# A change to a kernel

A Trainium2 kernel in Tile. Each change is traced through the code before it is run; then its result is given, and at the end why.

## The inputs

From the reference program:

~~~python
D_MODEL = 2048
BATCH = 1
SEQ = 256
DEPTH = 1
CHUNK = 64
Q_BLOCK = 128
ROPE_THETA = 500000.0
EPS = 1e-6
NEG_INF = -1e30
N_BRANCHES = 2
MLA_HEADS = 8
MLA_NOPE = 128
MLA_ROPE = 64
MLA_V = 128
MLA_Q_RANK = 512
MLA_KV_RANK = 256
DSA_HEADS = 8
DSA_KV_HEADS = 2
DSA_GROUP = DSA_HEADS // DSA_KV_HEADS
DSA_HEAD_DIM = 128
DSA_ROT = DSA_HEAD_DIM // 4
IDX_HEADS = 16
IDX_DIM = 64
IDX_ROT = IDX_DIM // 4
DSA_TOPK_MAX = 256
PEER_HEADS = 8
PEER_N_KEYS = 128
PEER_N_EXPERTS = PEER_N_KEYS * PEER_N_KEYS
PEER_KEY_DIM = 128
PEER_TOPK = 16
PEER_TOKEN_BLOCK = 128
IN_SIZES = (
    MLA_Q_RANK,
    MLA_KV_RANK,
    MLA_ROPE,
    DSA_HEADS * DSA_HEAD_DIM,
    DSA_KV_HEADS * DSA_HEAD_DIM,
    DSA_KV_HEADS * DSA_HEAD_DIM,
    IDX_HEADS * IDX_DIM,
    IDX_DIM,
    IDX_HEADS,
    N_BRANCHES * D_MODEL,
)
IN_WIDTH = sum(IN_SIZES)
D_MIX = D_MODEL
MLSTM_WIDTH = D_MIX // 2
MLSTM_HEADS = 4
MLSTM_HEAD_DIM = MLSTM_WIDTH // MLSTM_HEADS
MLSTM_CHUNK = 128
CONV_WIDTH = 4
def setup_inputs(seed=0):
    out = dict(first_inputs(seed))
    for name, value in second_inputs(seed + 1).items():
        if name != "x":
            out[name + "_2"] = value
    return out
def setup_inputs(seed=0):
    import zlib
    import numpy as np
    out = dict(_drawn_inputs(seed))
    spreads = {}
    factors = {}
    for name, (base, spread) in spreads.items():
        noise = np.random.default_rng([zlib.crc32(name.encode()), seed]).standard_normal(out[name].shape)
        drawn = base * np.exp(spread * noise) if base else spread * noise
        out[name] = __import__('jax').numpy.asarray(drawn.astype(out[name].dtype))
    for name, factor in factors.items():
        out[name] = (out[name] * factor).astype(out[name].dtype)
    return out
~~~

## The kernel

This version passes the check below. Parts that the changes do not touch are left out, as marked.

~~~python
from contextlib import ExitStack
import numpy as np
import concourse.bass as bass
import concourse.tile as tile
from concourse import mybir
dt = mybir.dt
F32, F32R, F16, U32, I32 = dt.float32, dt.float32r, dt.float16, dt.uint32, dt.int32
AF = mybir.ActivationFunctionType
OP = mybir.AluOpType
AX = mybir.AxisListType
P = 128
T = 256
TB = 2
D = 2048
KD = D // P
EPS = 1e-6
LOW = -3.0e38
SOON = 800
class Halves:
    def __init__(self, tiles, h):
        self.tiles, self.h = tiles, h
    def __getitem__(self, at):
        i, a = divmod(at[1].start, self.h)
        return self.tiles[i][at[0], a:a + at[1].stop - at[1].start]
class Ctx:
    def __init__(self, ctx, tc):
        self.tc, self.nc = tc, tc.nc
        nc = self.nc
        pool = lambda name, bufs, **kw: ctx.enter_context(tc.tile_pool(name=name, bufs=bufs, **kw))
        self.const = pool("const", 1)
# ... lines 31 to 36 stand in the diff
        nc.gpsimd.memset(self.pad3.tile([P, 112], F32, name="pad"), 0.0)
        self.ps = pool("psum", 2, space=bass.MemoryType.PSUM)
        it = self.const.tile([P, P], F32, name="iota_f")
        nc.gpsimd.iota(it, pattern=[[1, P]], base=0, channel_multiplier=-1,
                       allow_small_or_imprecise_dtypes=True)
        self.diff = it
        self.ident = self.const.tile([P, P], F32, name="ident")
        nc.vector.tensor_scalar(self.ident, it, 0.0, None, op0=OP.is_equal)
        self.iota = self.const.tile([P, P], F16, name="iota_h")
        nc.gpsimd.iota(self.iota, pattern=[[1, P]], base=0, channel_multiplier=0,
                       allow_small_or_imprecise_dtypes=True)
        self.half_pi = self.const.tile([P, 1], F32, name="half_pi")
        nc.vector.memset(self.half_pi, float(np.pi / 2))
        self.x = self.state.tile([P, TB, D], F32, name="x")
        self.sq = self.small.tile([P, TB, 4], F32, name="x_sq")
        self.sq2 = self.small.tile([P, TB, 4], F32, name="x_sq2")
        self.twice, self.first, self.normed, self.done, self.fused = False, {}, {}, set(), {}
        self.bg = []
        self.late = []
# ... lines 56 to 58 left out
        self.lo = [None, None]
# ... lines 60 to 66 left out
    def load_x(self, src, tb):
        for c in range(4):
            cc = slice(c * 512, (c + 1) * 512)
            self.nc.sync.dma_start(self.x[:, tb, cc], src[tb * P:(tb + 1) * P, cc])
            self.square(self.x[:, tb, cc], self.sq[:, tb, c:c + 1])
    def square(self, src, dst):
        junk = self.ps.tile([P, 512], F32, name="ps_u", bufs=2)
        self.nc.scalar.activation(junk, src, AF.Square, accum_out=dst)
    def add_x(self, tb, c, ps, last=True):
        xx = self.x[:, tb, c * 512:(c + 1) * 512]
        self.nc.vector.tensor_tensor(xx, xx, ps, op=OP.add)
        if last:
            self.square(xx, self.sq[:, tb, c:c + 1])
    def sum_sq(self, tb, sq):
        ss = self.small.tile([P, 1], F32, name="ss", bufs=4)
        self.nc.vector.tensor_reduce(ss, sq[:, tb], AX.X, OP.add)
        return ss
    def gain(self, g, pool, tag, bufs):
        gb = pool.tile([P, D], F32, name="gain", tag=tag, bufs=bufs)
        self.nc.gpsimd.dma_start(gb, bass.AP(tensor=g.tensor, offset=g.offset, ap=[[0, P], [1, D]]))
        return gb
    def normed_cols(self, tb, c):
        if tb not in self.normed:
            self.normed[tb] = self.wp.tile([P, D], F32, name="normed", tag="big", bufs=2)
        return self.normed[tb][:, c * 512:(c + 1) * 512]
    def ahead(self, eng, tb, c, gb):
        cc = slice(c * 512, (c + 1) * 512)
        eng.tensor_tensor(self.normed_cols(tb, c), self.x[:, tb, cc], gb[:, cc], op=OP.mult)
        self.done.add((tb, c))
    def norm_begin(self, tb):
        v = self.nc.vector
        ss = self.sum_sq(tb, self.sq)
        if self.twice:
            s2 = self.sum_sq(tb, self.sq2)
            e = self.small.tile([P, 1], F32, name="rs_e", bufs=2)
            v.tensor_scalar(e, ss, EPS / D, EPS * EPS, op0=OP.mult, op1=OP.add)
            rs = self.rsqrt(s2, 1.0 / D, e)
            self.first[tb] = ss
        else:
            rs = self.rsqrt(ss, 1.0 / D)
        for c in range(4):
# ... lines 108 to 111 left out
            elif (tb, c) not in self.done:
                v.tensor_scalar(n, self.x[:, tb, cc], rs, None, op0=OP.mult)
            elif c % 2:
                self.nc.scalar.activation(n, n, AF.Copy, scale=rs)
            else:
                v.tensor_scalar(n, n, rs, None, op0=OP.mult)
            self.done.discard((tb, c))
    def step(self, n):
        self.credit = min(self.credit, 0.0) + n
        idle = 0
        while self.credit > 0 and idle < len(self.bg):
            lane = self.bg.pop(0)
            try:
                with self.behind(self.lo[0]), self.behind(self.lo[1]):
# ... lines 126 to 131 left out
    def pin(self, lane):
        while True:
            while self.hold:
                yield 0
            with self.behind(self.lo[0]), self.behind(self.lo[1]):
                took = next(lane, None)
            if took is None:
                return
            yield took
    def lane(self):
        chain = []
        def run():
            while True:
                while not chain:
                    yield 0
                x = chain.pop(0)
                if x is None:
                    return
                yield from x
        self.bg.append(run())
        return chain
    def drain(self):
        while self.bg:
            self.credit = 0.0
# ... lines 156 to 170 stand in the diff
            nc.scalar.copy(hi[i], raw[i])
        for i in range(2):
            m = max(0, min(h, (2 - i) * h - pool))
            if m < h:
                self.lo[1] = nc.gpsimd.tensor_tensor(lo[i][:, m:], raw[i][:, m:], hi[i][:, m:].bitcast(F32), op=OP.subtract)
            if m:
                self.lo[0] = nc.vector.tensor_tensor(lo[i][:, :m], raw[i][:, :m], hi[i][:, :m].bitcast(F32), op=OP.subtract)
        return Halves(hi, h), Halves(lo, h)
    def products(self, items, left, half=None):
        def mm(out, w, h, start, stop):
            a, b = (w, h) if left else (h, w)
            self.last_mm = self.nc.tensor.matmul(out, lhsT=a, rhs=b, start=start, stop=stop)
        for i, (out, w, h, start, stop) in enumerate(items):
            mm(out, w[0], h[0], start, False)
            mm(out, w[0], h[1], False, False)
            if half and 4 * i >= 3 * len(items):
                half()
# ... lines 188 to 193 stand in the diff
        self.products([(ps[tb], (cut(wh, j), cut(wl, j)), (hh[:, k, tt(tb)], hl[:, k, tt(tb)]), k == first, k == last)
                       for j, k in enumerate(ks) for tb in tbs], False, half)
    def lead_products(self, ps, tiles, hh, hl, kg, n):
        for tb in range(TB):
            for i, (wh, wl) in enumerate(tiles):
                self.row_products(ps, wh, wl, hh, hl, range(i * kg, (i + 1) * kg), n, (tb,))
    def lead_cols(self, src, hh, hl, dst):
        tiles = [self.weights(src[i], pool=(2048, 1024)[i]) for i in range(2)]
        ps = [self.ps.tile([P, T], F32, name="ps_u", bufs=2) for _ in range(TB)]
        self.lead_products(ps, tiles, hh, hl, 8, T)
        pt = self.ps.tile([P, 2, T], F32, name="ps_g", bufs=2)
        for tb in range(TB):
            r = self.two.tile([P, T], F32, name="lead", tag="two_a", bufs=2)
            self.nc.scalar.copy(r, ps[tb])
            for i in range(2):
                self.nc.tensor.transpose(pt[:, i, tb * P:(tb + 1) * P], r[:, i * P:(i + 1) * P], self.ident)
        for i in range(2):
            dst(i, pt[:, i])
    def split(self, hi, lo, src):
        self.nc.scalar.copy(hi, src)
        return self.nc.vector.tensor_tensor(lo, src, hi.bitcast(F32), op=OP.subtract)
    def rstd(self, src, n, name):
        nc = self.nc
        junk = self.ps.tile([P, 512], F32, name="ps_u", bufs=2)
        ss = self.small.tile([P, 1], F32, name=name, tag="rs", bufs=2)
        nc.scalar.activation(junk[:, :n], src, AF.Square, accum_out=ss)
# ... lines 220 to 226 stand in the diff
        v.tensor_scalar(m, m, -0.5, None, op0=OP.mult)
        for _ in range(3):
            v.scalar_tensor_tensor(q, r, m, r, op0=OP.mult, op1=OP.mult)
            self.last = v.scalar_tensor_tensor(r, q, 1.5, r, op0=OP.add, op1=OP.mult)
# ... lines 231 to 241 stand in the diff
                for c in range(4):
                    ps = self.ps.tile([P, 4, P], F32, name="ps_v", bufs=4)
                    for j in range(4):
                        self.nc.tensor.transpose(ps[:, j], n[:, (4 * c + j) * P:(4 * c + j + 1) * P], self.ident)
                    kk = slice(4 * c, 4 * c + 4)
                    split = self.split(hh[:, kk, tt], hl[:, kk, tt], ps)
        if self.twice:
            def scale():
                for tb in range(TB):
                    with self.behind(split):
                        r = self.rsqrt(self.first[tb], 1.0 / D)
                    for c in range(4):
                        o = self.x[:, tb, c * 512:(c + 1) * 512]
                        with self.behind(split):
                            self.nc.vector.tensor_scalar(o, o, r, None, op0=OP.mult)
                        yield 0.4
            self.bg.append(scale())
            self.twice = False
        return hh, hl
# ... lines 261 to 268 stand in the diff
GS = 2.0 ** 15
def peer(K, wq, keys, u, v, g_out, g_next=None, dst=None, later=None):
    nc, ctx = K.nc, ExitStack()
    nq = wq.shape[0]
    split_heads = nq == NH
# ... lines 274 to 284 stand in the diff
    idx = rp.tile([P, TB, 2 * NH, SEL], U32, name="idx")
    def top16(vals, idx, s):
        nc.vector.max(vals[:, 0:8], s)
        nc.vector.max_index(idx[:, 0:8], vals[:, 0:8], s)
        nc.vector.match_replace(s, vals[:, 0:8], s, LOW)
        nc.vector.max(vals[:, 8:16], s)
        nc.vector.max_index(idx[:, 8:16], vals[:, 8:16], s)
    def first_tops(S, hp):
        for tb in range(TB):
            top16(vals[:, tb, hp], idx[:, tb, hp], S[:, tb])
            yield 1.0
    def cols(ps, w):
        K.products([(ps, [p[:, k * P:(k + 1) * P] for p in w], (hh[:, k], hl[:, k]), k == 0, k == KD - 1)
                    for k in range(KD)], True)
    chain = K.lane()
    def scores(q, qt):
        halves = 2 if split_heads else 1
        sp = [K.ps.tile([P, TB, P], F32, name="ps_g", bufs=2) for _ in range(halves)]
        for tb in range(TB):
            tt = slice(tb * P, (tb + 1) * P)
            if split_heads:
                for h in range(2):
                    nc.tensor.matmul(sp[h][:, tb], lhsT=qt[h * 64:(h + 1) * 64, tt],
                                     rhs=kt[h * 64:(h + 1) * 64, q], start=True, stop=True)
            else:
                nc.tensor.matmul(sp[0][:, tb], lhsT=qt[:, tt], rhs=kt[:, q % 2], start=True, stop=True)
        for h in range(halves):
            S = rp.tile([P, TB, P], F32, name="scores", bufs=2)
            nc.scalar.copy(S, sp[h])
            chain.append(first_tops(S, halves * q + h))
    def query(q, ps):
        qt = rp.tile([P, T], F32, name="qT", bufs=2)
        nc.scalar.copy(qt, ps)
        scores(q, qt)
    K.lead_cols(wq, hh, hl, query)
    K.step(3.0 if split_heads else 2.0)
    for q in range(2, nq):
        w = K.weights(wq[q], pool=QP)
        ps = K.ps.tile([P, T], F32, name="ps_u", bufs=2)
# ... lines 324 to 329 stand in the diff
    def routing(tb):
        v3, i3 = vals[:, tb], idx[:, tb]
        idf = i3.bitcast(F32)
        nc.vector.tensor_copy(idf, i3)
        v4 = v3.rearrange("p (h two) k -> p h two k", two=2)
        i4 = idf.rearrange("p (h two) k -> p h two k", two=2)
        cand = K.wp.tile([P, NH, NC], F32, name="cand", tag="big", bufs=2)
        o = 0
        for a0, n, m in RECTS:
            B = [P, NH, n, m]
            nc.vector.tensor_tensor(cand[:, :, o:o + n * m].rearrange("p h (a b) -> p h a b", a=n),
                                    v4[:, :, 0, a0:a0 + n, None].to_broadcast(B),
                                    v4[:, :, 1, None, 0:m].to_broadcast(B), op=OP.add)
            o += n * m
        yield 1.1
        tv = rp.tile([P, NH, SEL], F32, name="tv")
        ti = rp.tile([P, NH, SEL], U32, name="ti")
        for h in range(NH):
            top16(tv[:, h], ti[:, h], cand[:, h])
            yield 0.7
        new = lambda name, d=F32: rp.tile([P, NH, SEL], d, name=name)
        dif = new("dif")
        nc.vector.tensor_tensor(dif, tv, tv[:, :, 0:1].to_broadcast([P, NH, SEL]), op=OP.subtract)
        nc.scalar.activation(dif, dif, AF.Exp)
        p_, m1, ms, m3 = new("pos"), new("m1"), new("ms"), new("m3")
        pu, su, au = tv.bitcast(U32), ti, ms.bitcast(U32)
# ... lines 356 to 370 left out
        sm = rp.tile([P, NH], F32, name="sm")
        v.tensor_reduce(sm, dif, AX.X, OP.add)
        v.reciprocal(sm, sm)
        G = dif
# ... lines 375 to 377 left out
        for half, pf in enumerate((p_, m1)):
            oh = K.wp.tile([P, NH, SEL, SEL], F32, name="oh", tag="big", bufs=2)
# ... lines 380 to 386 left out
        idx2 = rp.tile([P, 2, HK], F32, name="idx2")
# ... lines 388 to 390 left out
        ps = K.ps.tile([P, 4, P], F32, name="ps_g", bufs=2)
# ... lines 392 to 395 left out
        nc.scalar.copy(i1T[:, tt], ps[:, 0])
        nc.scalar.copy(i2T[:, tt], ps[:, 1])
        nc.scalar.activation(gh[:, tt], ps[:, 2], AF.Copy, scale=GS)
        v.scalar_tensor_tensor(gl[:, tt], ps[:, 2], GS, gh[:, tt], op0=OP.mult, op1=OP.subtract)
        ready[tb] = True
        yield 0.5
    NJ = 64
    TG = 8
    st = {}
    def gates(r, on_pool):
        def prepare(t0):
            oh1 = K.two.tile([P, TG, P], F16, name="oh1", tag="two_a", bufs=2)
            for t in range(TG):
                e = nc.gpsimd if t < on_pool else nc.vector
                one = e.tensor_scalar(oh1[:, t], K.iota, i1T[:, t0 + t:t0 + t + 1], None, op0=OP.is_equal)
                if t < on_pool:
                    K.lo[1] = one
            oh2 = rp.tile([P, TG, NJ], F16, name="oh2", bufs=2)
            b2 = lambda a: a[:, t0:t0 + TG, None].to_broadcast([P, TG, NJ])
            nc.vector.tensor_tensor(oh2, K.iota[:, None, r * NJ:(r + 1) * NJ].to_broadcast([P, TG, NJ]),
                                    b2(i2T), op=OP.is_equal)
# ... lines 417 to 423 stand in the diff
            for t in range(TG):
                nc.tensor.matmul(ps[:, t], lhsT=oh1[:, t], rhs=rh[:, t], start=True, stop=False)
                nc.tensor.matmul(ps[:, t], lhsT=oh1[:, t], rhs=rl[:, t], start=False, stop=True)
            for q in range(4):
                nd = min(max(st["done"] - 16 * q, 0), 16)
                src = lambda a, b: ps[:, :, 16 * q + a:16 * q + b].rearrange("p t j -> p j t")
                dst = lambda a, b: st["A"][q][:, a:b, t0:t0 + TG]
                if nd:
                    nc.vector.scalar_tensor_tensor(dst(0, nd), src(0, nd), 1.0 / GS, dst(0, nd),
                                                   op0=OP.mult, op1=OP.mult)
                if nd < 16:
                    nc.scalar.activation(dst(nd, 16), src(nd, 16), AF.Copy, scale=1.0 / GS)
            st["groups"] = t0 // TG + 1
        last = None
        for t0 in range(0, T, TG):
            while not ready[t0 // P]:
                if last:
                    use(*last)
# ... lines 442 to 448 stand in the diff
            last = (t0,) + new
        use(*last)
        yield 0.9
    chain += [routing(0), routing(1), None]
    for r in range(2):
        st.update(done=0, groups=0, A=[rp.tile([P, 16, T], F32, name="acts", tag="acts", bufs=4) for _ in range(4)])
# ... lines 455 to 475 stand in the diff
        if later is not None:
            K.bg.append(K.pin(later(rp)))
            later = None
        K.hold = False
        end = r == 1
        ext = {}
        for dh in range(2):
            acc = [[K.ps.tile([P, 512], F32, name="ps_v", bufs=4) for _ in range(2)] for _ in range(TB)]
            def tile_v(jp):
                a = st["A"][jp // 8][:, (2 * jp) % 16:(2 * jp) % 16 + 2]
                ch = K.two.tile([P, 2, T], F32R, name="coef_hi", tag="two_a", bufs=2)
                cl = K.two.tile([P, 2, T], F32R, name="coef_lo", tag="two_b", bufs=2)
                K.split(ch, cl, a)
                wh, wl = K.weights(v[dh, r * NJ // 2 + jp])
                def mm(tbs, cs):
                    at = lambda jj, c: slice(jj * 1024 + c * 512, jj * 1024 + (c + 1) * 512)
                    tt = lambda tb: slice(tb * P, (tb + 1) * P)
                    K.products([(acc[tb][c], (wh[:, at(jj, c)], wl[:, at(jj, c)]), (ch[:, jj, tt(tb)], cl[:, jj, tt(tb)]),
                                 jp == 0 and jj == 0, jp == NJ // 2 - 1 and jj == 1)
                                for jj in range(2) for tb in tbs for c in cs], False)
# ... lines 496 to 508 left out
            def first_half():
                ext["g"] = K.gain(g_out, rp, "acts", 4)
                if dst is None:
                    ext["g2"] = K.gain(g_next, rp, "acts", 4)
                    ext["sum"] = rp.tile([P, TB, 1024], F32, name="sum", tag="acts", bufs=4)
# ... lines 514 to 523 left out
            for jp in range(NJ // 2 - tail):
                tile_v(jp)(range(TB), range(2))
                K.step(2.0)
                if pair and jp == 25:
# ... lines 528 to 531 left out
            mms = [tile_v(jp) for jp in range(NJ // 2 - tail, NJ // 2)]
            K.last = None
            for tb in range(TB):
                after = K.last_mm if pair and tb else None
# ... lines 536 to 545 left out
                if pair and dst is not None:
                    rs = K.rsqrt(K.sum_sq(tb, K.sq), 1.0 / D)
                    for c in (2, 0, 3, 1):
                        cc = slice(c * 512, (c + 1) * 512)
                        o = K.x[:, tb, cc]
                        if c < 2:
                            nc.scalar.activation(o, o, AF.Copy, scale=rs)
# ... lines 553 to 560 left out
def two_pi_parts(scale, n=4):
    from fractions import Fraction
    pi2 = Fraction(628318530717958647692528676655900576839433879875021, 10 ** 50)
    rest, parts = pi2 * Fraction(scale), []
    for _ in range(n):
# ... lines 566 to 574 left out
def reduce_angle(K, r, n, scales=TWO_PI_SCALES):
# ... lines 576 to 583 left out
def mix1(K, I):
# ... lines 585 to 588 left out
    ps_g = lambda shape: K.ps.tile(shape, F32, name="ps_g", bufs=2)
    ps_u = lambda shape: K.ps.tile(shape, F32, name="ps_u", bufs=2)
    ps_v = lambda shape: K.ps.tile(shape, F32, name="ps_v", bufs=4)
    nc.gpsimd.memset(wt([P, 8], "pad", 1), 0.0)
    grow = b8([P, D], "gain_row")[0:1]
# ... lines 594 to 596 left out
    gb = b8([P, D], "gain")
# ... lines 598 to 601 left out
    K.fine = 2
    tiles = []
    for tb in range(TB):
        K.load_x(I["x"], tb)
        if tb == 0:
            for c in range(4):
# ... lines 608 to 610 left out
                if c < 2:
                    nc.vector.tensor_tensor(K.normed_cols(0, c), K.x[:, 0, cc], ps, op=OP.mult)
                    K.done.add((0, c))
                else:
                    K.fused[0, c] = ps
                nc.scalar.copy(gb[:, cc], ps)
        tiles.append(K.weights(I["in_cq"][tb], pool=1024))
# ... lines 618 to 622 left out
    hh, hl = K.norm_T()
# ... lines 624 to 626 left out
    posi = K.two.tile([NF, T], I32, name="posi", tag="two_a", bufs=2)
    pap = I["positions"]
    nc.gpsimd.dma_start(posi, bass.AP(tensor=pap.tensor, offset=pap.offset, ap=[[0, NF], [1, T]]))
    gq = K.two.tile([P, 512], F32, name="gq", tag="two_b", bufs=2)
    nc.gpsimd.dma_start(gq, bass.AP(tensor=I["mla_q_norm_g"].tensor, offset=I["mla_q_norm_g"].offset, ap=[[0, P], [1, 512]]))
    gkv = K.two.tile([P, 256], F32, name="gkv", tag="two_b", bufs=2)
    nc.gpsimd.dma_start(gkv, bass.AP(tensor=I["mla_kv_norm_g"].tensor, offset=I["mla_kv_norm_g"].offset, ap=[[0, P], [1, 256]]))
    fsel = K.wp.tile([NF, 2, 3, P], F32, name="rope_sel", tag="big", bufs=2)
# ... lines 635 to 637 left out
    def tables():
        buf = K.wp.tile([NF, 4, T], F32, name="angles", tag="big", bufs=2)
# ... lines 640 to 645 left out
        nc.scalar.activation(c, n, AF.Sin, bias=K.half_pi[0:NF], scale=-1.0)
        yield 2
        for kind in range(3):
            ps = ps_g([P, 2, T])
            for k, src in enumerate((c, s)):
                nc.tensor.matmul(ps[:, k], lhsT=fsel[:, k, kind], rhs=src, start=True, stop=True)
            nc.scalar.copy(cosF[:, kind], ps[:, 0])
            nc.scalar.copy(sinF[:, kind], ps[:, 1])
            yield 1
    def rows(src, n, kg, step=2):
        ps = [(ps_g if tiles else ps_v)([P, 512]) for _ in range(TB)]
        if tiles:
            K.lead_products([p[:, :n] for p in ps], tiles, hh, hl, kg, n)
        for i in range(len(tiles), KD // kg):
            wh, wl = K.weights(src[i], kg * n)
            K.row_products([p[:, :n] for p in ps], wh, wl, hh, hl, range(i * kg, (i + 1) * kg), n)
# ... lines 662 to 666 left out
    def cols(out, w, off, nk, bh, bl):
        K.products([(out, [p[:, off + k * P:off + (k + 1) * P] for p in w], (bh[:, k], bl[:, k]), k == 0, k == nk - 1)
                    for k in range(nk)], True)
    def norm_rows(ps, n, g, dst):
        nk = n // P
        nms = []
        for tb in range(TB):
            r = K.rstd(ps[tb][:, :n], n, "rs")
            nm = K.two.tile([P, 512], F32, name="normed", tag="two_a", bufs=2)[:, :n]
            nc.vector.scalar_tensor_tensor(nm, ps[tb][:, :n], r, g, op0=OP.mult, op1=OP.mult)
            nms.append(nm)
        def rest():
            for tb, nm in enumerate(nms):
                pt = ps_g([P, 4, P])
                for i in range(nk):
                    nc.tensor.transpose(pt[:, i], nm[:, i * P:(i + 1) * P], K.ident)
                K.split(dst[:, 0, :, tb * P:(tb + 1) * P], dst[:, 1, :, tb * P:(tb + 1) * P], pt[:, :nk])
        K.defer(rest)
    def rope(dst, ps, kinds):
        raw = K.two.tile([P, T], F32, name="rope_raw", tag="two_a", bufs=2)
        nc.scalar.copy(raw, ps)
        m = wt([P, T], "rope_m", 3, tag="one")
        n = 64 if kinds == (1,) else P
        for a in range(0, n, 32):
            kind = kinds[a * len(kinds) // P]
            b = slice(a ^ 32, (a ^ 32) + 32)
            nc.vector.tensor_tensor(m[a:a + 32], raw[b], sinF[b, kind], op=OP.mult)
        for i, kind in enumerate(kinds):
            r = slice(i * P // len(kinds), (i + 1) * P // len(kinds))
            nc.gpsimd.tensor_tensor(dst[r], raw[r], cosF[r, kind], op=OP.mult)
# ... lines 697 to 703 left out
    ps = rows(I["in_kv"], 272, 4, 3)
    norm_rows(ps, 256, gkv, ckvT)
    for tb in range(TB):
        nc.scalar.activation(iw[:, tb], ps[tb][:, 256:272], AF.Copy, scale=0.25)
    ps = rows(I["in_dv"], 256, 8)
    for tb in range(TB):
        nc.scalar.copy(dv[:, tb], ps[tb][:, :256])
# ... lines 711 to 716 left out
    def in_t(i):
        w = K.weights(I["in_t"][i])
        ps = ps_u([P, T])
        cols(ps, w, 0, KD, hh, hl)
        K.flush()
        return ps
    both = K.two.tile([P, T], F32, name="k_both", tag="two_a", bufs=2)
    rope(both, in_t(0), (0, 2))
    for dst, src in ((kpe, 0), (kix, 64)):
        for i in range(2):
            for a in range(0, 64, 32):
                nc.scalar.copy(dst[64 * i + a:64 * i + a + 32, i], both[src + a:src + a + 32])
    qn = b8([P, 8, T], "q_nope")
    qp = K.wp.tile([P, 4, T], F32, name="q_pe", tag="big", bufs=2)
    for i in range(3):
        w = K.weights(I["uq"][i])
        for c in range(4):
            ps = ps_u([P, T])
            cols(ps, w, c * 512, 4, cqT[:, 0], cqT[:, 1])
            K.flush()
            if i < 2:
                nc.scalar.copy(qn[:, i * 4 + c], ps)
# ... lines 739 to 741 left out
    w = K.weights(I["uk"])
    for c in range(8):
        ps = ps_u([P, T])
        cols(ps, w, c * 256, 2, ckvT[:, 0], ckvT[:, 1])
        K.flush()
        nc.scalar.copy(kn[:, c], ps)
    va = b8([P, TB, 1024], "v_mla")
    w = K.weights(I["uv"])
    for tb in range(TB):
        tt = slice(tb * P, (tb + 1) * P)
        for c in range(2):
# ... lines 753 to 755 left out
            nc.scalar.copy(va[:, tb, c * 512:(c + 1) * 512], ps)
    def attention(dst, scores, V, scale, bias):
        for hp in range(4):
            pT = wt([P, 2, TB, T], "probsT", 1, tag="four")
            for tb in range(TB):
                n = (tb + 1) * P
                S = ps_v([P, 2, T])
# ... lines 763 to 765 left out
                e = K.two.tile([P, 2, T], F32, name="probs", tag="two_b", bufs=2)
                if bias is None:
                    m64 = S[:, :, n - 64:n]
                    nc.vector.tensor_tensor(m64, m64, mask[:, 0, None, 64:P].to_broadcast([P, 2, 64]), op=OP.add)
                    src = S
                else:
                    src = wt([P, 2, T], "biased", 1)
                    nc.vector.tensor_tensor(src[:, :, :n], S[:, :, :n],
                                            bias[:, tb, None, :n].to_broadcast([P, 2, n]), op=OP.add)
                mx = wt([P, 2], "mx")
                nc.vector.tensor_reduce(mx, src[:, :, :n], AX.X, OP.max)
                nc.vector.tensor_scalar(mx, mx, -scale, None, op0=OP.mult)
                yield 1
                sm = wt([P, 2], "sm")
                for h in range(2):
                    nc.scalar.activation(e[:, h, :n], src[:, h, :n], AF.Exp, bias=mx[:, h:h + 1], scale=scale,
# ... lines 782 to 790 left out
                nc.scalar.copy(pT[:, :, :tb + 1, tb * P:(tb + 1) * P], tp[:, :, :tb + 1])
# ... lines 792 to 798 left out
            nc.scalar.copy(dst[:, 2 * hp:2 * hp + 2], o)
# ... lines 800 to 808 left out
    iq = K.wp.tile([P, 8, T], F32, name="iq", tag="big", bufs=2)
# ... lines 810 to 816 left out
    def indexer():
        for tb in range(TB):
            n = (tb + 1) * P
            acc = wt([P, T], "index", 1)[:, :n]
            for h in range(16):
# ... lines 822 to 824 left out
                rl = wt([P, T], "relu", 3, tag="one")
                nc.scalar.activation(rl[:, :n], ps[:, :n], AF.Relu, scale=0.125)
                nc.vector.scalar_tensor_tensor(acc, rl[:, :n], iw[:, tb, h:h + 1],
# ... lines 828 to 850 left out
    mg = wt([P, KD, T], "merged", 1)
    def gate(i, dst):
        w = K.weights(I["in_gates"][i])
        ps = ps_u([P, T])
        cols(ps, w, 0, KD, hh, hl)
        nc.scalar.activation(dst, ps, AF.Sigmoid)
    for i in range(KD):
# ... lines 858 to 861 left out
    for src in (oa, ob):
        hi, lo = b8([P, 8, T], "o_hi", F32R), b8([P, 8, T], "o_lo", F32R)
        K.split(hi, lo, src)
        oT.append((hi, lo))
    for i in range(KD):
        g1 = wt([P, T], "gate1", 3, tag="one")
        gate(KD + i, g1)
        w = K.weights(I["w_ab"][i])
        ps = ps_v([P, 2, T])
        for b in range(2):
            cols(ps[:, b], w, b * 1024, 8, *oT[b])
# ... lines 873 to 876 left out
    mh, ml = K.hT(0)
# ... lines 878 to 881 left out
def out_proj(K, src, hh, hl, gb, order=(0, 1, 2, 3), groups=((0,), (1,), (2,), (3,)), ready=None):
    nc = K.nc
    for group in groups:
        end = group[-1] == 3
        bank = lambda j: dict(name="ps_v", bufs=4) if j < 2 else dict(name="ps_u", bufs=2)
        ps = {c: [K.ps.tile([P, 512], F32, **bank(j)) for _ in range(TB)] for j, c in enumerate(group)}
        def tile_o(c, i):
            wh, wl = K.weights(src[c * 4 + i])
            def mm(*tbs):
                K.row_products(ps[c], wh, wl, hh, hl, range(4 * i, 4 * i + 4), 512, tbs, 4 * order[0], 4 * order[-1] + 3)
# ... lines 892 to 899 left out
        for c, i in seq[:len(seq) - pair]:
            if ready and c == 0:
                ready(i)
# ... lines 903 to 943 left out
def s5_prepare(K, I, dram):
    return lambda rp: _s5_prepare(K, I, dram, rp)
def _s5_prepare(K, I, dram, rp):
    nc, v, g = K.nc, K.nc.vector, K.nc.gpsimd
    prm = K.wp.tile([P, 64, NB], F32, name="s5_prm", tag="big", bufs=2)
    slot = iter(range(64))
    new = lambda n=1: (lambda s: prm[:, s[0]:s[0] + n] if n > 1 else prm[:, s[0]])([next(slot) for _ in range(n)])
    lr, li, dt_ = new(), new(), new()
    g.dma_start(prm[:, 0:3], I["s5_lam"])
    t, x, th, ar, ai, den, fr, fi = (new() for _ in range(8))
    iscr = new().bitcast(I32)
    mag, c, s = (new() for _ in range(3))
    first = new(16)
    pw = [(first[:, 2 * k], first[:, 2 * k + 1]) for k in range(8)]
    A, G = [(new(4), new(4)) for _ in range(2)]
# ... lines 959 to 967 left out
    nc.scalar.activation(c, t, AF.Sin, bias=K.half_pi, scale=-1.0)
    at = lambda z, k: (z[0][:, k], z[1][:, k])
    v.tensor_tensor(A[0][:, 0], mag, c, op=OP.mult)
    v.tensor_tensor(A[1][:, 0], mag, s, op=OP.mult)
    ai = A[1][:, 0]
    v.tensor_scalar(ar, A[0][:, 0], 1.0, None, op0=OP.subtract)
# ... lines 974 to 978 left out
    fr, fi = at(G, CH - 1)
# ... lines 980 to 998 left out
    for k in range(1, CH):
        yield from cmul(at(A, k), at(A, (k - 1) // 2), at(A, k // 2))
        yield from cmul(at(G, CH - 1 - k), (fr, fi), at(A, k - 1))
# ... lines 1002 to 1007 left out
    for k in range(1, 8):
        (a, b), (a2, b2) = pw[k - 1], pw[k]
# ... lines 1010 to 1012 left out
        v.scalar_tensor_tensor(b2, a, 2.0, b, op0=OP.mult, op1=OP.mult)
        yield 1.8
        v.tensor_tensor(t, a2, a2, op=OP.mult)
        v.tensor_tensor(x, b2, b2, op=OP.mult)
# ... lines 1017 to 1020 left out
        v.tensor_tensor(b2, b2, t, op=OP.mult)
        yield 1.3
    W = K.wp.tile([P, 2, 1024], F32, name="s5_work", tag="big", bufs=2)
# ... lines 1024 to 1038 left out
    for i in range(8):
# ... lines 1040 to 1045 left out
        for part, k, op in ((0, 1, OP.subtract), (1, 0, OP.add)):
            g.tensor_tensor(tab[:, part], big(part), fine(0), op=OP.mult)
            g.tensor_tensor(tm, big(k), fine(1), op=OP.mult)
            g.tensor_tensor(tab[:, part], tab[:, part], tm, op=op)
        dk = rp.tile([P, 4, CN], F32, name="s5_decay", tag="scores", bufs=2)
# ... lines 1051 to 1056 left out
    def expand(e, i, out, a, z, tmp, conj):
        B = [P, 4, CH, 32]
        tm = tmp.rearrange("p (b k r) -> p b k r", b=4, k=CH)
        aa = lambda part: a[:, :, part, None, :].to_broadcast(B)
        zz = lambda part: z[part][:, :, 4 * i:4 * i + 4].rearrange("p k b -> p b k")[:, :, :, None].to_broadcast(B)
        for part, op in ((0, OP.add if conj else OP.subtract), (1, OP.subtract if conj else OP.add)):
            e.tensor_tensor(out[:, :, part], aa(0), zz(part), op=OP.mult)
            yield 0.9
            e.tensor_tensor(tm, aa(1), zz(1 - part), op=OP.mult)
            yield 0.9
            e.tensor_tensor(out[:, :, part], out[:, :, part], tm, op=op)
# ... lines 1068 to 1071 left out
    def inputs(i):
        bc = rp.tile([P, 2, 4, 2, 32], F32, name="s5_bc", tag=("vals", "idx")[i % 2])
        g.dma_start(bc, I["s5_bc"][i])
        dg = rp.tile([P, 4, 32], F32, name="s5_dg", tag="scores", bufs=2)
        g.dma_start(dg, I["s5_dg"][i])
        return bc, dg
    ahead = inputs(0)
    yield 1
    for i in range(8):
        bc, dg = ahead
        yield from expand(v, i, w1, bc[:, 0], G, spare, True)
        for _ in expand(g, i, w2, bc[:, 1], A, spare2, False):
            pass
        yield 1
        pt = K.ps.tile([P, 4, P], F32, name="ps_g", bufs=2)
        for k in range(4):
            nc.tensor.transpose(pt[:, k], flat[:, k], K.ident)
        kc = K.ps.tile([P, 4, 32], F32, name="ps_g", bufs=2)
        for q in range(4):
            for part in range(2):
                nc.tensor.matmul(kc[:, q], lhsT=flat[:, 2 * q + part], rhs=bc[:, 1, q, part],
                                 start=part == 0, stop=part == 1)
        yield 1
        nc.scalar.copy(flat[:, 0:4], pt)
        ks = rp.tile([P, 4, 32], F32, name="s5_kc", tag="qT", bufs=2)
        v.tensor_tensor(ks, kc, dg, op=OP.add)
        pt = K.ps.tile([P, 4, P], F32, name="ps_g", bufs=2)
        for k in range(4):
            nc.tensor.transpose(pt[:, k], flat[:, 4 + k], K.ident)
        yield 1
        nc.scalar.copy(flat[:, 4:8], pt)
        g.dma_start(dram["w2"][i], W[:, 1])
        if i < 7:
            ahead = inputs(i + 1)
        yield 1
        g.dma_start(dram["w1"][i], flat.rearrange("p n f -> p (n f)"))
        g.dma_start(dram["kc"][i], ks.rearrange("p q o -> p (q o)"))
    dram["done"] = True
def s5_dram(K, ctx):
    dp = ctx.enter_context(K.tc.tile_pool(name="s5_dram", bufs=1, space=bass.MemoryType.DRAM))
    tile = lambda name, *shape: dp.tile(list(shape), F32, name="s5_" + name)
    return dict(w1=tile("w1", 8, P, 1024), w2=tile("w2", 8, P, 1024), kc=tile("kc", 8, P, P), tab=tile("tab", 8, P, 768),
                u=tile("u", 8, P, T), y=tile("y", 2, P, T), done=False)
def mix2(K, I, dram):
    nc, tc, ctx = K.nc, K.tc, ExitStack()
    v, act, pe, g = nc.vector, nc.scalar, nc.tensor, nc.gpsimd
    mp = ctx.enter_context(tc.tile_pool(name="mix2", bufs=1))
    wt = lambda shape, name, bufs=1, dtype=F32, tag=None: mp.tile(shape, dtype, name=name, tag=tag or name, bufs=bufs)
    ps_g = lambda shape: K.ps.tile(shape, F32, name="ps_g", bufs=2)
    ps_u = lambda shape: K.ps.tile(shape, F32, name="ps_u", bufs=2)
    ps_v = lambda shape: K.ps.tile(shape, F32, name="ps_v", bufs=4)
    while not dram["done"]:
        K.credit = 0.0
        K.step(1)
    hh, hl = K.norm_T()
    def load(shape, name, src, tag=None):
        t = wt(shape, name, tag=tag) if tag != "big" else K.wp.tile(shape, F32, name=name, tag="big", bufs=2)
        nc.gpsimd.dma_start(t, src)
        return t
    w1 = K.wp.tile([P, 2, 4, 2, P], F32, name="s5_w1", tag="big", bufs=2)
    w2 = K.wp.tile([P, 2, 4, 2, P], F32, name="s5_w2", tag="big", bufs=2)
    in_q, in_k = wt([P, 2048], "s5_q", tag="qT"), wt([P, 2048], "s5_k", tag="kT")
# ... lines 1134 to 1146 left out
    v.tensor_scalar(maskT, K.diff, 0.0, NEG, op0=OP.is_lt, op1=OP.mult)
    def in_cols(src):
        w = K.weights(src, pool=CP)
        ps = ps_u([P, T])
        items = [(ps, [p[:, k * P:(k + 1) * P] for p in w], (hh[:, k], hl[:, k]), k == 0, k == KD - 1) for k in range(KD)]
# ... lines 1152 to 1170 left out
    def s5_in(i):
        px = X[i] = ps_v([P, 2, 4, CN])
        for q in range(4):
            for part in range(2):
                pe.matmul(px[:, part, q], lhsT=w1[:, i % 2, q, part], rhs=us[i % 5][:, q], start=True, stop=True)
    def s5_scan(i):
# ... lines 1177 to 1181 left out
        xt = K.two.tile([P, 2, T], F32, name="s5_xt", tag="two_a", bufs=2)
        v.tensor_tensor(xt[:, 0], m1[:, 0], m2[:, 1], op=OP.subtract)
        v.tensor_tensor(xt[:, 1], m2[:, 0], m1[:, 1], op=OP.add)
        st = wt([P, 2, T], "m1", 2)
        for part in range(2):
            v.tensor_tensor_scan(st[:, part], tab[:, 2], xt[:, part], 0.0, op0=OP.mult, op1=OP.add)
        m3 = wt([P, 2, T], "m2", 2)
        m4 = K.two.tile([P, 2, T], F32, name="s5_m4", tag="two_a", bufs=2)
        g.tensor_tensor(m3, st, cb, op=OP.mult)
        v.tensor_tensor(m4, st, sb, op=OP.mult)
        s = S[i] = K.two.tile([P, 2, 4, CN], F32, name="s5_s", tag="two_b", bufs=2)
# ... lines 1193 to 1195 left out
    def s5_y(i):
        s, j = S.pop(i), i % 5
        Y = ps_v([P, 4, CN])
        for q in range(4):
            pe.matmul(Y[:, q], lhsT=kt[j][:, q].rearrange("p s o -> p (s o)"), rhs=us[j][:, q], start=True, stop=False)
            for part in range(2):
                pe.matmul(Y[:, q, 1:], lhsT=w2[i % 3][:, q, part], rhs=s[:, part, q, 0:CN - 1], start=False, stop=part == 1)
        yy = wt([P, T], "s5y", 2)
        act.activation(yy, Y.rearrange("p q t -> p (q t)"), AF.Gelu)
# ... lines 1205 to 1211 left out
    def s5_glu(i):
        ab = ps_g([P, 2, T])
        for part in range(2):
            pe.matmul(ab[:, part], lhsT=glu[:, i, part], rhs=yT[:, i % 2], start=True, stop=True)
# ... lines 1216 to 1242 left out
    def u_in(i, ps):
        act.copy(uT[:, i].rearrange("p (s c) -> p s c", s=CH), steps(ps))
# ... lines 1245 to 1249 left out
    K.lead_cols(I["in2_u"], hh, hl, u_in)
# ... lines 1251 to 1258 left out
    for c in range(3):
        ps = [ps_u([P, 512]) for _ in range(TB)]
        for i in range(4):
            wh, wl = K.weights(I["in2_v"][c * 4 + i], 4 * 344, pool=VP)
            K.row_products([p[:, :344] for p in ps], wh, wl, hh, hl, range(4 * i, 4 * i + 4), 344, half=lambda: K.step(SS))
            K.step(SS)
        for tb in range(TB):
            a = c * 344
            while a < min((c + 1) * 344, 1024):
                h, o = divmod(a, 256)
                n = min(256 - o, (c + 1) * 344 - a)
                act.copy(va[:, tb, h, o:o + n], ps[tb][:, a - c * 344:a - c * 344 + n])
# ... lines 1271 to 1273 left out
    def gates():
# ... lines 1275 to 1277 left out
        ps = ps_g([4, 2, T])
# ... lines 1279 to 1281 left out
        act.copy(li, ps[:, 0])
        act.copy(x, ps[:, 1])
# ... lines 1284 to 1325 left out
        act.copy(col[:, 0:2], pc[:, 0:2])
        act.activation(col[:, 2:4], pc[:, 2:4], AF.Exp)
        act.copy(col[:, 4], pc[:, 4])
        R.update(nm=x, sint=sint, col=col)
# ... lines 1330 to 1332 left out
    def conv(dst, ps, i):
        y = wt([P, T], "conv_y", 2, tag="s5y")
        act.activation(y, ps, AF.Copy, scale=cw[:, i, 3:4])
# ... lines 1336 to 1339 left out
    def head(h):
# ... lines 1341 to 1347 left out
        pe.matmul(nb[:, 0:T], lhsT=sel[:, h], rhs=R["nm"], start=True, stop=True)
        pe.matmul(nb[:, T:T + P], lhsT=sel[:, h], rhs=R["sint"], start=True, stop=True)
        qs = wt([P, 2, P], "qs", 2, tag="m1")
        v.scalar_tensor_tensor(qs, qT[:, 2 * h:2 * h + 2, P:T], 1.0 / 16,
# ... lines 1352 to 1358 left out
        for i in range(2):
            pc = ps_g([P, 257])
            pe.matmul(pc, lhsT=kw[:, i], rhs=va[:, 0, h], start=True, stop=True)
            act.copy(C0[:, i], pc)
        st = ps_g([P, 2, P])
        for c in range(2):
            cc = slice(c * P, (c + 1) * P)
            for i in range(2):
                pe.matmul(st[:, c], lhsT=kT[:, 2 * h + i, cc], rhs=qT[:, 2 * h + i, cc], start=i == 0, stop=i == 1)
        v.scalar_tensor_tensor(W, st, 1.0 / 16, W, op0=OP.mult, op1=OP.mult)
# ... lines 1369 to 1384 left out
        for num, den in zip(nums, dens):
            hn = wt([P, T], "hn", 2, tag="s5sg")
            ss = wt([P, 1], "ss", 2)
            act.activation(hn, num[:, 0:256], AF.Square, scale=den, accum_out=ss)
# ... lines 1389 to 1391 left out
        for num, den, hn, ss in zip(nums, dens, hns, sss):
            r = K.rsqrt(ss, 1.0 / 256)
            v.tensor_tensor(den, den, r, op=OP.mult)
            act.activation(hn, num[:, 0:256], AF.Copy, scale=den)
# ... lines 1396 to 1404 left out
    ready = dict(h=0)
    def heads():
        for h in range(MH):
            while ready["h"] <= h:
# ... lines 1409 to 1421 left out
        K.credit = 0.0
        K.step(1)
    qT, kT = wt([P, 8, T], "qT"), wt([P, 8, T], "kT")
    for h in range(MH):
        for i in range(4):
            dst = (qT if i < 2 else kT)[:, 2 * h + i % 2]
            conv(dst, in_cols(I["in2_qk"][4 * h + i]), 4 * h + i)
            K.step(SQ)
        ready["h"] = h + 1
    ch, cl = K.hT(0)
    def before(i):
# ... lines 1433 to 1435 left out
        src, k = (ys, 8) if i >= 2 else (so, 0)
        K.split(ch[:, 4 * i:4 * i + 4], cl[:, 4 * i:4 * i + 4], src[:, 4 * i - k:4 * i - k + 4])
    K.drain()
    out_proj(K, I["w_out_2"], ch, cl, K.gain(I["norm2_g"], mp, "qT", 1), (2, 3, 0, 1), ((0, 1, 2), (3,)), before)
# ... lines 1440 to 1498 left out
def layout2(a):
# ... lines 1500 to 1512 left out
    st = lambda x: x.reshape(32, 128).T
    o["s5_lam"] = np.ascontiguousarray(np.stack([st(get("s5_lambda_re_2")), st(get("s5_lambda_im_2")),
                                                 st(np.repeat(get("s5_log_dt_2")[:, None], 64, 1))], 1))
    bc = np.zeros((2, 64, 2, 32, 2, 2, 16), np.float32)
    for part, n in enumerate(("re", "im")):
        b, c = get(f"s5_b_{n}_2").reshape(32, 2, 64, 16), get(f"s5_c_{n}_2").reshape(32, 2, 16, 64)
        for g in range(2):
            bc[g, :, 0, :, part, g] = b[:, g].transpose(1, 0, 2)
            bc[g, :, 1, :, part, g] = c[:, g].transpose(2, 0, 1)
# ... lines 1522 to 1527 left out
    gl = np.zeros((8, 16, 8, 2, 8, 16), np.float32)
    for g in range(8):
        gl[g, :, :, :, g, :] = x[:, g].transpose(1, 0, 2, 3)
    o["s5_glu"] = gl.reshape(128, 8, 2, 128)
# ... lines 1532 to 1558 left out
        K = Ctx(ctx, tc)
# ... lines 1560 to 1565 left out
def kernel(**inputs):
# ... lines 1567 to 1570 left out
    I = {n: nc.dram_tensor("in_" + n, a.shape, dt.from_np(a.dtype), kind="ExternalInput").ap() for n, a in arrays.items()}
    out = nc.dram_tensor("out", (T, D), F32, kind="ExternalOutput").ap()
# ... lines 1573 to 1575 left out
    return r.results[0]["out"].reshape(1, T, D)
~~~

## The check

Each version is built for the chip and then run in the instruction-level simulator with its race detector on. The run must end, and the outputs must be finite and agree with the reference within bounds. A version can fail by a data race, a semaphore race, a deadlock, NaN or inf, wrong values, a read of memory that it has not written, or a refusal by the build. The simulator fills memory that was never written with NaN and refuses most reads of bytes that still belong to an earlier tile. Tile gives a tile its slot at its first write; tiles of one tag take their slots in the order in which the code first writes them, while other ready work may be reordered; a deadlock over slots is found when the kernel is built.

## Change 1, to the kernel above

~~~diff
--- before.py
+++ after.py
@@ -31,6 +31,7 @@
         self.small = pool("small", 1)
         self.state = pool("state", 1)
         self.wp = pool("weights", 2)
+        self.ring, self.slot = self.wp.tile([P, 4 * (D // 2) + 8], F32R, name="w_lo", bufs=1), 0
         self.two = pool("pairs", 2)
         self.pad3 = pool("pad3", 1, side="right")
         self.top = pool("hT", 1, side="right")
@@ -156,15 +157,18 @@
             self.step(1)
     def behind(self, ins):
         return self.tc.issue_after(getattr(ins, "ins", ins)) if ins is not None else ExitStack()
-    def weights(self, src, n=D, pool=0):
+    def weights(self, src, n=D, pool=0, shift=8):
         with self.behind(self.last if self.fine > 0 else None):
-            return self.weights_now(src, n, pool)
-    def weights_now(self, src, n, pool):
+            return self.weights_now(src, n, pool, shift)
+    def weights_now(self, src, n, pool, shift):
         nc = self.nc
         self.fine -= 1
         h = n // 2
-        raw, hi, lo = ([self.wp.tile([P, D // 2], d, name=nm, bufs=4)[:, :h] for _ in range(2)]
-                       for nm, d in (("w_raw", F32), ("w_hi", F32R), ("w_lo", F32R)))
+        raw, hi = ([self.wp.tile([P, D // 2], d, name=nm, bufs=4)[:, :h] for _ in range(2)]
+                   for nm, d in (("w_raw", F32), ("w_hi", F32R)))
+        at = [(self.slot + i) % 4 * (D // 2) + shift for i in range(2)]
+        lo = [self.ring[:, a:a + h] for a in at]
+        self.slot += 2
         for i in range(2):
             nc.sync.dma_start(raw[i], src[:, i * h:(i + 1) * h])
         for i in range(2):
@@ -188,6 +192,12 @@
                 half = None
         for out, w, h, start, stop in items:
             mm(out, w[1], h[0], False, stop)
+    def wide_products(self, ps, w, both):
+        for k in range(KD):
+            self.nc.tensor.matmul(ps, lhsT=w[0][:, k * P:(k + 1) * P], rhs=both[:, :, k], start=k == 0, stop=k == KD - 1)
+        for k in range(KD):
+            self.last_mm = self.nc.tensor.matmul(ps[:, 1], lhsT=w[1][:, k * P:(k + 1) * P], rhs=both[:, 0, k],
+                                                 start=False, stop=k == KD - 1, skip_group_check=True)
     def row_products(self, ps, wh, wl, hh, hl, ks, n, tbs=range(TB), first=0, last=KD - 1, half=None):
         cut = lambda p, j: p[:, j * n:(j + 1) * n]
         tt = lambda tb: slice(tb * P, (tb + 1) * P)
@@ -220,7 +230,7 @@
         return self.rsqrt(ss, 1.0 / n)
     def rsqrt(self, ss, scale, eps=EPS):
         v = self.nc.vector
-        m, q, r = (self.small.tile([P, 1], F32, name=nm, bufs=3) for nm in ("rs_m", "rs_q", "rs_r"))
+        m, q, r = (self.small.tile([P, 1], F32, name=nm, bufs=n) for nm, n in (("rs_m", 2), ("rs_q", 3), ("rs_r", 3)))
         v.tensor_scalar(m, ss, scale, eps, op0=OP.mult, op1=OP.add)
         v.tensor_scalar(q.bitcast(I32), m.bitcast(I32), 1, None, op0=OP.logical_shift_right)
         v.tensor_scalar(r.bitcast(I32), q.bitcast(I32), -1.0, float(0x5f3759df), op0=OP.mult, op1=OP.add)
@@ -231,11 +241,11 @@
         return r
     def hT(self, shift=8):
         both = self.top.tile([P, 2 * KD * T + 8], F32R, name="hT")[:, shift:shift + 2 * KD * T]
-        both = both.rearrange("p (two k t) -> p two k t", two=2, k=KD)
-        return both[:, 0], both[:, 1]
-    def norm_T(self):
+        self.both = both.rearrange("p (two k t) -> p two k t", two=2, k=KD)
+        return self.both[:, 0], self.both[:, 1]
+    def norm_T(self, shift=8):
         with self.tc.high_priority(SOON):
-            hh, hl = self.hT()
+            hh, hl = self.hT(shift)
             for tb in range(TB):
                 n = self.normed.pop(tb)
                 tt = slice(tb * P, (tb + 1) * P)
@@ -261,8 +271,8 @@
 SEL = 16
 QP = 1536
 UP = 1280
-S0 = 2.8
-S1 = 2.0
+S0 = 2.4
+S1 = 1.6
 G0 = 6
 NH = 8
 HK = NH * SEL
@@ -274,11 +284,11 @@
     rp = ctx.enter_context(K.tc.tile_pool(name="route", bufs=1))
     kt = rp.tile([P, keys.shape[1], P], F32, name="keysT", tag="acts", bufs=4)
     nc.gpsimd.dma_start(kt, keys)
-    hh, hl = K.norm_T()
+    hh, hl = K.norm_T(0)
+    both = K.both
     i1T = rp.tile([P, T], F32, name="i1T")
     i2T = rp.tile([P, T], F16, name="i2T")
     gh = rp.tile([P, T], F16, name="g_hi")
-    gl = rp.tile([P, T], F16, name="g_lo")
     iota16 = rp.tile([P, SEL], F32, name="iota16")
     nc.vector.tensor_copy(iota16, K.iota[:, :SEL])
     vals = rp.tile([P, TB, 2 * NH, SEL], F32, name="vals")
@@ -324,6 +334,8 @@
         cols(ps, w)
         query(q, ps)
         K.step(3.0 if split_heads else 2.0)
+    gl = rp.tile([P, T], F32, name="g_lo", tag="qT", bufs=2)
+    part = rp.tile([P, T], F32, name="part", tag="qT", bufs=2)
     ready = [False] * TB
     RECTS = ((0, 1, 16), (1, 3, 8), (4, 4, 4), (8, 8, 2))
     NC = sum(n * m for _, n, m in RECTS)
@@ -417,7 +429,8 @@
             rh = rp.tile([P, TG, NJ], F16, name="rh", bufs=2)
             rl = rp.tile([P, TG, NJ], F16, name="rl", bufs=2)
             nc.vector.tensor_tensor(rh, oh2, b2(gh), op=OP.mult)
-            nc.vector.tensor_tensor(rl, oh2, b2(gl), op=OP.mult)
+            for t in range(TG):
+                nc.scalar.activation(rl[:, t], oh2[:, t], AF.Copy, scale=gl[:, t0 + t:t0 + t + 1])
             return oh1, rh, rl
         def use(t0, oh1, rh, rl):
             ps = K.ps.tile([P, TG, NJ], F32, name="ps_g", bufs=2)
@@ -442,7 +455,7 @@
                     last = None
                 yield 0
             new = prepare(t0)
-            yield 1.8 + 0.17 * (TG - on_pool)
+            yield 1.2 + 0.17 * (TG - on_pool)
             if last:
                 use(*last)
                 yield 0.9
@@ -455,21 +468,23 @@
         K.bg.append(gates(r, 8 if r else G0))
         K.hold = True
         for jp in range(NJ // 2):
-            ps = K.ps.tile([P, 2, T], F32, name="ps_u", bufs=2)
             for jj in range(2):
                 if jp == NJ // 2 - 1 and jj:
                     K.fine = 3
-                w = K.weights(u[r * NJ + jp * 2 + jj], pool=0 if r or ready[0] else UP)
-                cols(ps[:, jj], w)
+                ps = K.ps.tile([P, 2, T], F32, name="ps_u", bufs=2)
+                w = K.weights(u[r * NJ + jp * 2 + jj], pool=0 if r or ready[0] else UP, shift=0)
+                K.wide_products(ps, w, both)
+                nc.scalar.copy(part, ps[:, 1])
+                nc.vector.tensor_tensor(part, ps[:, 0], part, op=OP.add)
+                a = st["A"][jp // 8][:, (2 * jp) % 16 + jj]
+                tg = st["groups"] * TG
+                if tg:
+                    nc.scalar.activation(part[:, :tg], part[:, :tg], AF.Gelu)
+                    nc.vector.tensor_tensor(a[:, :tg], a[:, :tg], part[:, :tg], op=OP.mult)
+                if tg < T:
+                    nc.scalar.activation(a[:, tg:], part[:, tg:], AF.Gelu)
+                st["done"] = 2 * jp + jj + 1
                 K.step(1.5 if r else S1 if ready[1] else S0)
-            a = st["A"][jp // 8][:, (2 * jp) % 16:(2 * jp) % 16 + 2]
-            tg = st["groups"] * TG
-            if tg:
-                nc.scalar.activation(ps[:, :, :tg], ps[:, :, :tg], AF.Gelu)
-                nc.vector.tensor_tensor(a[:, :, :tg], a[:, :, :tg], ps[:, :, :tg], op=OP.mult)
-            if tg < T:
-                nc.scalar.activation(a[:, :, tg:], ps[:, :, tg:], AF.Gelu)
-            st["done"] = 2 * jp + 2
         while st["groups"] < T // TG:
             K.credit = 0.0
             K.step(1)
~~~

### Trace

1. Hunks in order.
   - `__init__`: one tile `self.ring`, `[P, 4104]` F32R, tag `w_lo`, one buffer; `slot` = 0.
   - `weights`: takes `shift`; `lo` becomes two ring windows instead of two rotating tiles.
   - `wide_products`: new, 16 matmuls 512 columns wide, then 16 on `ps[:, 1]`.
   - `rsqrt`: `rs_m` has 2 buffers, not 3.
   - `hT`/`norm_T`: keep `self.both`; `peer` uses shift 0.
   - `S0`, `S1` and the gates' yield: pacing only.
   - `gl`: moves from its own F16 tile to F32 under tag `qT`, `bufs=2`; `part` is new under the same tag.
   - `prepare`: `rl` is made by eight ScalarE activations scaled by `gl`.
   - u loop: one bank per `jj`, sum through `part`, `done` advanced per `jj`.

2. Ring. Call 0 with shift 8 gives `at` = 8, 1032; call 1 gives 2056, 3080, ending at 4104, the tile's width. With shift 0 the windows start at 0, 1024, 2048, 3072. Do windows of different shifts corrupt each other? A shift-0 window at 1024 shares elements 1024..1031 with the shift-8 window 8..1032. Both are accesses to one tile, so their overlap is tracked as a write after reads and ordered. `Halves(lo, h)` indexes each window from 0, and each is fully written by the `:m` and `m:` subtractions before a matmul reads it. This closes.

3. Space. `w_lo` grows from 4 × 4096 = 16384 to 16416 bytes per partition. One `rs_m` buffer goes, and the 512-byte F16 `gl` goes from `rp`. `part` and the new `gl` are 1024 bytes each, the size of the existing `qT` slots. Growth is negligible.

4. `wide_products`. `ps` is `[P, 2, 256]` fp32: 2 KiB, one bank. `both[:, :, k]` is `[P, 2, 256]`, 512 moving columns, F32R like the weights. At k = 0 `start` clears the bank's bits and overwrites all 512 columns; k = 1..15 add. The second loop has `start=False` on columns 256..511. Could it overwrite rather than add? The Trainium skill's PSUM page says a matmul without the first flag adds where the bit is set, and that the last flag has no effect. The bits were set by the first loop, so `ps[:, 0]` = wh·hh and `ps[:, 1]` = wh·hl + wl·hh. The sum is the old product. Values hold.

5. u loop. `nc.scalar.copy(part, ps[:, 1])`, then VectorE adds `ps[:, 0]` and `part`: one PSUM input, one SBUF input, legal. The two engines' accesses to the bank are ordered by the dependency through `part`. With jp = 0, jj = 0, `tg` = 0: Gelu writes all of `a`, and `done` = 1. A middle trip with `groups` = 5 has `tg` = 40: columns 0..39 multiply what the gates wrote, the rest are Gelu. At the last trip `done` = 64. No `K.step` falls between reading `groups` and setting `done`, so each (row, group) is multiplied once. This closes.

6. `rl`. `scale=gl[:, t]` is a `[P, 1]` F32 pointer for ScalarE; `gl[:, tt]` is written in `routing` before `ready[tb] = True`, and `prepare` runs only after that flag. The output is F16 in SBUF. Legal and written.

7. `rs_m`. Each `rsqrt` uses `m` only within its own chain, so two buffers only add a wait.

8. Tag `qT` in `rp`. Which tiles hold its two slots, and until when? The query tiles `qT` end once their scores are done. Then `gl` is read by `prepare` in r = 0 and again in r = 1. `part` is allocated once outside `for r in range(2)` and written in every u trip of both rounds. So both slots are held from r = 0 until late in r = 1. Does anyone else ask for this tag in between?

9. Yes: `ks = rp.tile([P, 4, 32], F32, name="s5_kc", tag="qT", bufs=2)` in `_s5_prepare`, which runs in the same `rp` through `later(rp)`. `K.bg.append(K.pin(later(rp)))` stands after r = 0's gates have finished and before r = 0's v phase; it sets `later = None`, so it happens in r = 0. `K.hold = False` follows and releases the lane. It pauses only when r = 1 sets `K.hold = True`.

10. How far does the lane get in r = 0? The v phase has two `dh` passes of about 32 trips, each `K.step(2.0)`: about 128 credits. Printed lane costs include seven `pw` trips of at least 1.8 + 1.3 (about 22), `cmul` for k = 1..3, and an eight-trip table loop. Each trip of the last loop then costs at least 3.6 for `expand` plus several yields of 1, nearer 8 to 10. Some yields are in lines left out, so the exact trip is not countable; with a plausible 60 to 90 before the last loop, several trips fit in r = 0.

11. Follow the emitted trips. `v.tensor_tensor(ks, kc, dg, ...)` for i = 0 needs a `qT` slot, but `gl` and `part` have readers later in program order. That instruction is set aside and other ready work continues. `kc` of i = 0 keeps one of the two `ps_g` banks until `ks` reads it. The next `pt` and `pt` of i = 1 pass through the other bank. Then `kc` of i = 1 takes that bank, and its `ks` waits behind the first. Both `ps_g` slots are now stuck.

12. Can r = 1 free them? Its gates need `ps = K.ps.tile([P, TG, NJ], F32, name="ps_g", bufs=2)` in `use`, first written after the pending `ps_g` tiles. `prepare` stops once the two `oh1` buffers are full, so `gl` keeps readers. `part` cannot finish either: `nc.vector.tensor_tensor(a[:, :tg], a[:, :tg], part[:, :tg], ...)` waits for gate values in `a`, and the next `part` write waits for that read. The cycle is `ks` → `gl`/`part` → gates → `ps_g` → `kc` → `ks`. If only one trip were emitted in r = 0, one bank would remain and the cycle would not close by this route.

13. In the old code `gl` had its own tile and the u loop used PSUM, so `qT` was empty when `ks` came. The change removes that freedom.

14. Weighing: the ring, the bank accumulation and the pacing all close, and no value or space fault was found. The remaining fault is the shared `qT` tag, met by the builder when slots cannot be given out. Its one uncertainty is how many lane trips fall in r = 0, which depends on unprinted yields. The forecast is a deadlock over slots at build time.

Verdict before the run: it deadlocks (chance of passing: 27 in 100).

### Result

The version deadlocked.

~~~text
DeadlockException: Deadlock detected!
Tile s5_dg_14820 (needed by I-14821, InstDMACopy from kernel.py::1091) is waiting for a slot of tag 'scores' of pool 'route' (bufs=2); all of that tag's slots are held by s5_dg_14358, s5_dg_14588.
Tile s5_kc_14539 (needed by I-14540, InstTensorTensor from kernel.py::1112) is waiting for a slot of tag 'qT' of pool 'route' (bufs=2); all of that tag's slots are held by g_lo_7376, part_7377.
Tile ps_g_14761 (needed by I-14762, InstMatmult from kernel.py::1107) is waiting for a slot of tag 'ps_g' (without tag= or offset=, a tile's tag is its name) of pool 'psum' (bufs=2); all of that tag's slots are held by ps_g_14529, ps_g_14756.
Tile oh1_15116 (needed by I-15117, InstTensorScalarPtr from kernel.py::422) is waiting for a slot of tag 'two_a' of pool 'pairs' (bufs=2); all of that tag's slots are held by oh1_14958, oh1_15026.
Tile rh_15127 (needed by I-15129, InstTensorTensor from kernel.py::431) is waiting for a slot of tag 'rh' (without tag= or offset=, a tile's tag is its name) of pool 'route' (bufs=2); all of that tag's slots are held by rh_14969, rh_15037.
Tile rl_15128 (needed by I-15130, InstActivation from kernel.py::433) is waiting for a slot of tag 'rl' (without tag= or offset=, a tile's tag is its name) of pool 'route' (bufs=2); all of that tag's slots are held by rl_14970, rl_15038.
Tile oh2_15357 (needed by I-15358, InstTensorTensor from kernel.py::427) is waiting for a slot of tag 'oh2' (without tag= or offset=, a tile's tag is its name) of pool 'route' (bufs=2); all of that tag's slots are held by oh2_15125, oh2_15265.
Tile w_hi_15535 (needed by I-15539, InstTensorCopy from kernel.py::175) is waiting for a slot of tag 'w_hi' (without tag= or offset=, a tile's tag is its name) of pool 'weights' (bufs=4); all of that tag's slots are held by w_hi_15373, w_hi_15374, w_hi_15465, w_hi_15466.
[cut]
~~~

## Trying a fix

Steps 8, 9 and 11 found this fault. `s5_kc_14539` waits for tag `qT`, held by `g_lo_7376` and `part_7377`; `ps_g_14529` and `ps_g_14756` are the stuck banks. The printed message is cut. `ks` needs a slot outside `qT`.

~~~diff
--- before.py
+++ after.py
@@ -1109,5 +1109,5 @@
         yield 1
         nc.scalar.copy(flat[:, 0:4], pt)
-        ks = rp.tile([P, 4, 32], F32, name="s5_kc", tag="qT", bufs=2)
+        ks = rp.tile([P, 4, 32], F32, name="s5_kc", bufs=1)
         v.tensor_tensor(ks, kc, dg, op=OP.add)
         pt = K.ps.tile([P, 4, P], F32, name="ps_g", bufs=2)
~~~

`ks` no longer waits for `gl` or `part`, so it reads `kc` and frees its `ps_g` bank and `dg`. One buffer suffices: the next `ks` waits only for the store of the previous one, which precedes it. The slot takes 512 bytes per partition, just what the old F16 `gl` gave back, so space should hold. A later deadlock or a value fault hidden by this one remains the risk, and it looks small. Chance of passing: 83 in 100.

The patched version passed the check.

The run confirms that with its own tag `ks` closes no cycle, and that the build, the race check and the values hold; the patched version was not run on a chip. The patch cures the fault for the check. It gives up the second buffer, so one trip's add waits for the previous trip's store of `ks`. Another place to mend is the `tag="qT"` of `gl` or `part`, at more space; no run tried it.

## Why change 1 failed

A tile's slot stays taken until its last access, and tiles of one tag get slots in code order. The second half comes from the check's text; the first is inferred from the holders that the message names. Before the change, `gl` had its own tile and the u loop summed in PSUM, so only the short-lived query tiles had used `qT` when `ks` asked for it. After it, `gl` and `part` hold both slots into r = 1, and their last readers there depend on gate work that needs the `ps_g` banks stuck behind `ks`.

On a chip. The build stops while the instructions are being ordered, so no program exists and nothing reaches a chip.

The trace in hindsight. Steps 8, 9 and 12 decided it. Step 11 is right that both `ps_g` slots are stuck, but false in that `pt` of i = 1 passes through the other bank and in "`kc` of i = 1 takes that bank": the message has the `kc` matmul of i = 1 still waiting for `ps_g_14761`, and the second holder, `ps_g_14756`, is `pt` of i = 1. That `pt` very likely stays taken because its copy overwrites `flat[:, 0:4]`, which the waiting `kc` matmuls must read first. Step 10's count of lane trips rested on left-out yields and a guess; the result settles that enough ran, since three `s5_dg` tiles (14358, 14588, 14820) are named. The patched version takes only `ks` off `qT` and passes, so the rest of the change stands in this check.

To carry over. When a change gives a tile that lives across a loop the tag of an older short-lived tile, search every user of that tag in the same pool, including generators handed that pool later, and check whether the long-lived readers depend on them.
